# A change to a kernel

A Trainium2 kernel in Tile. Each change is traced through the code before it is run; then its result is given, and at the end why.

## The inputs

From the reference program:

~~~python
D_MODEL = 1024
BATCH = 1
SEQ = 256
DEPTH = 2
CTX_LEN = 256
GRID_W = 64
N_MIXERS = 2
D_FF = 4 * D_MODEL
S5_GROUP_CH = 16
S5_GROUPS = D_MODEL // S5_GROUP_CH
S5_STATE = 64
S5_DT_MIN = 1e-3
S5_DT_MAX = 1e-1
GDN_KEY_HEADS = 8
GDN_VALUE_HEADS = 16
GDN_HEAD_DIM = 128
GDN_QK_DIM = GDN_KEY_HEADS * GDN_HEAD_DIM
GDN_V_DIM = GDN_VALUE_HEADS * GDN_HEAD_DIM
GDN_CHUNK = 64
GDN_CONV = 5
GDN_IN_DIM = 2 * GDN_QK_DIM + 2 * GDN_V_DIM + 4 * GDN_VALUE_HEADS
N_S5_LAYERS = (DEPTH + 1) // 2
N_GDN_LAYERS = DEPTH // 2
NORM_EPS = 1e-6
kernel_name = 'hybrid_s5_gated_deltanet_dit'
~~~

The reference program's inputs, by name, type and shape:

~~~text
x: float32 [1, 256, 1024]
c: float32 [1, 1024]
ctx: float32 [1, 256, 1024]
c_ctx: float32 [1024]
ada_w: float32 [2, 1024, 6144]
ada_b: float32 [2, 6144]
norm1_w: float32 [2, 1024]
norm2_w: float32 [2, 1024]
mlp_w1: float32 [2, 1024, 4096]
mlp_w2: float32 [2, 4096, 1024]
s5_lam_re: float32 [1, 2, 64, 64]
s5_lam_im: float32 [1, 2, 64, 64]
s5_log_dt: float32 [1, 2, 64]
s5_b_re: float32 [1, 2, 64, 64, 16]
s5_b_im: float32 [1, 2, 64, 64, 16]
s5_c_re: float32 [1, 2, 64, 16, 64]
s5_c_im: float32 [1, 2, 64, 16, 64]
s5_d: float32 [1, 1024]
s5_w_glu: float32 [1, 1024, 2048]
gdn_w_in: float32 [1, 1024, 6208]
gdn_conv_w: float32 [1, 5, 4096]
gdn_a_log: float32 [1, 2, 16]
gdn_dt_bias: float32 [1, 2, 16]
gdn_onorm_w: float32 [1, 128]
gdn_w_out: float32 [1, 2048, 1024]
final_norm_w: float32 [1024]
~~~

## The kernel

This version passes the check below. Parts that the changes do not touch are left out, as marked.

~~~python
from contextlib import ExitStack
import numpy as np
import concourse.bass as bass
import concourse.tile as tile
from concourse import mybir
from concourse._compat import with_exitstack
F32 = mybir.dt.float32
F32R = mybir.dt.float32r
F16 = mybir.dt.float16
BF16 = mybir.dt.bfloat16
AF = mybir.ActivationFunctionType
OP = mybir.AluOpType
class Clock:
# ... lines 14 to 31 left out
    def region(self, ap):
        lo = ap.offset
        if len(ap.ap):
            row = ap.ap[0][0]
            lo = lo % row if row > 0 and str(ap.space) != "MemoryType.DRAM" else 0
        hi = a = lo
# ... lines 38 to 54 left out
    def ready(self, ap):
        t = self.access(ap)
        lo, hi = self.region(ap)
        for a, b, e, *_ in self.wr.get(ap.tensor.name, ()):
            if a <= hi and lo <= b:
                t = max(t, e)
        return t
    def later(self, ap, eng):
        t = 0.0
        lo, hi = self.region(ap) if eng != "tensor" else (0, 1 << 30)
        for L in (self.wr, self.rd):
            for x in L.get(ap.tensor.name, ()):
                if x[0] <= hi and lo <= x[1]:
# ... lines 68 to 89 left out
    def done(self, ap, t, write, eng=None, start=0.0):
# ... lines 91 to 93 left out
        if write:
            lo, hi = self.region(ap)
            self.note(self.wr.setdefault(ap.tensor.name, []), lo, hi, t, eng, start)
        elif self.fill:
            self.note(self.rd.setdefault(ap.tensor.name, []), *self.region(ap), t, eng, start)
    def note(self, w, lo, hi, t, eng, start):
        if self.fill:
            for x in w:
                if lo <= x[0] and x[1] <= hi and x[3] == eng:
                    t, start = max(t, x[2]), max(start, x[4])
        w[:] = [x for x in w if x[0] < lo or x[1] > hi or self.fill and x[3] != eng][-24:] + [(lo, hi, t, eng, start)]
# ... lines 105 to 116 left out
    def shift(self, d):
# ... lines 118 to 120 left out
        for x in (self.wr, self.rd):
            for n in x:
                x[n] = [(lo, hi, t + d, eng, start + d) for lo, hi, t, eng, start in x[n]]
# ... lines 124 to 137 left out
    def issue(self, eng, op, args, kw):
# ... lines 139 to 155 left out
        else:
# ... lines 157 to 181 left out
            else:
                psum = any(bass.MemoryType.PSUM in str(x.space) for x in ins)
                extra = sum(hasattr(kw.get(k), "ap") for k in ("scale", "bias"))
# ... lines 185 to 264 left out
        self.gen, self.prio, self.after, self.eng = gen, prio, [a for a in after if a], eng
# ... lines 266 to 269 left out
    while live and not (until and all(t.end is not None for t in until)):
# ... lines 271 to 321 left out
def host_layout(i):
# ... lines 323 to 333 left out
    def rows(v):
        return v.reshape(2, 8, 2, 4, 64).transpose(2, 4, 0, 1, 3).reshape(128, 64)
    lam = [rows(a[n][0]) for n in ("s5_lam_re", "s5_lam_im")]
    lam.append(rows(np.broadcast_to(a["s5_log_dt"][0][:, :, None], (2, 64, 64))))
# ... lines 338 to 377 left out
class K:
    def __init__(self, ctx, tc, ins, outs):
        self.tc, self.nc, self.I, self.O = tc, Timed(tc), ins, outs
# ... lines 381 to 383 left out
        self.row = self.pool(ctx, "row", 2)
# ... lines 385 to 391 left out
    def pool(self, ctx, name, bufs, **kw):
        return ctx.enter_context(self.tc.tile_pool(name=name, bufs=bufs, **kw))
    def bank(self, name, tag="bank", **kw):
# ... lines 395 to 397 left out
    def rpow(self, ss, n, scale):
        nc = self.nc
        m = self.row.tile([128, n], F32, name="ms")
        nc.vector.tensor_scalar(m, ss, scale, EPS, op0=OP.mult, op1=OP.add)
# ... lines 402 to 404 left out
    def ada_init(self, pool):
# ... lines 406 to 409 left out
        nc.scalar.activation(th, cc, AF.Tanh, scale=0.5)
# ... lines 411 to 430 left out
    def ada(self, l, b, pool):
# ... lines 432 to 452 left out
        row = pool.tile([128, 512], F32, name="arow", tag="adab", bufs=1)
        nc.scalar.copy(row, acc)
# ... lines 455 to 462 left out
        for v in range(2):
            dst = self.mcol[l][:, 2 * b + v].rearrange("p s (j q) -> p j q s", j=2)
            nc.scalar.copy(dst, src[:, v, :, :, :, 0])
        yield
    def ada_steps(self, l, b, pool):
        ld, mm = self.ada_load(l, b), self.ada(l, b, pool)
        for kt in range(8):
# ... lines 470 to 472 left out
            next(mm)
            next(mm)
            yield
        for _ in mm:
            yield
    def s5_powers(self, lam):
        nc = self.nc
        W = 64
# ... lines 481 to 499 left out
        def exp_parts(x):
            th = t()
            nc.scalar.activation(th, x, AF.Tanh, scale=1.0 / 16)
# ... lines 503 to 529 left out
        sn, cs, sh = t(), t(), t()
        nc.scalar.activation(sn, ang, AF.Sin)
        nc.scalar.activation(cs, carg, AF.Sin)
        nc.scalar.activation(sh, ang, AF.Sin, scale=0.5)
# ... lines 534 to 543 left out
        tt(mag, cs, OP.mult, ar)
# ... lines 545 to 556 left out
        mr = tt(em, cs, OP.mult)
# ... lines 558 to 619 left out
    def s5_w(self, b):
# ... lines 621 to 625 left out
        for d in range(2):
            yield from self.Wslots.take()
            tmp = self.bank("wtmp", "scan", bufs=1).rearrange("p (g t c) -> p g t c", g=8, t=4)
            W = self.W[b, d] = E.tile([128, 8, 8, 16], F32, name="W", bufs=NW)
            self.mul_bc(nc.vector, W, tmp, eb[:, :, :, d], bc[:, :, d], d == 0)
            nc.scalar.copy(W0[:, d, 0:8], W[:, :, 7 if d == 0 else 0])
# ... lines 632 to 634 left out
    def s5_in(self, b):
        nc = self.nc
        for d in range(2):
            Sin = []
            for q in range(2):
# ... lines 640 to 644 left out
                nc.scalar.copy(s.rearrange("p a b -> p (a b)"), tp)
# ... lines 646 to 661 left out
            if d == 0:
                nc.scalar.copy(C[:, :, :, 1:32], xv[:, :, :, 0:31])
                nc.scalar.copy(L, xv[:, :, :, 31:63])
            else:
                nc.scalar.copy(C[:, :, :, 0:31], xv[:, :, :, 1:32])
                nc.scalar.copy(L[:, :, :, 0:31], xv[:, :, :, 33:64])
                nc.scalar.copy(L[:, :, :, 31:32], xv[:, :, :, 0:1])
# ... lines 669 to 674 left out
    def s5_v(self, b, Vv, eng, late):
# ... lines 676 to 685 left out
        nc.scalar.activation(C0, bc[:, 0], AF.Identity, scale=self.nsg)
# ... lines 687 to 695 left out
    def s5_k(self, p, late):
# ... lines 697 to 700 left out
        for e in range(2):
# ... lines 702 to 715 left out
            nc.scalar.copy(strip[:, e], sp[:, 0:480])
# ... lines 717 to 728 left out
        for e in range(2):
# ... lines 730 to 737 left out
            nc.scalar.copy(self.yT[:, b], yp)
# ... lines 739 to 741 left out
    def s5_xn(self):
# ... lines 743 to 756 left out
        for s in range(2):
            for t in range(2):
                nc.scalar.activation(xn[:, :, s, t], xt[:, s, t].rearrange("p (g c) -> p g c", c=16), AF.Identity,
                                     scale=r[:, 2 * s + t:2 * s + t + 1])
# ... lines 761 to 767 left out
    def s5_u(self, pool):
# ... lines 769 to 781 left out
        nc.scalar.copy(md.rearrange("p a g s -> p a s g"), mp[:, 0:256].rearrange("p (a s g) -> p a s g", a=2, s=2))
# ... lines 783 to 790 left out
    def s5_scan(self, lo, hi):
        V = self.nc.vector
        for n in range(lo, hi):
            def at(n, swap=False):
                v = self.X[n // 32][:, :, :, 0]
                rs, ds, cs = v.ap[1][0], v.ap[2][0], 32
                n = n % 32
                return bass.AP(tensor=v.tensor, offset=v.offset + cs * n + (rs if swap else 0),
                               ap=[list(v.ap[0]), [-rs if swap else rs, 2], [ds + cs * (31 - 2 * n), 2], [1, 32]])
# ... lines 800 to 806 left out
    def s5_out(self, b, s):
        nc = self.nc
        Hs = self.late.tile([128, 2, 2, 4, 32], F32, name="Hs", bufs=NHS)
        for ri in range(2):
            for g2 in range(2):
                src = self.X[s][g2 * 64:g2 * 64 + 64, ri, :, :, 4 * b:4 * b + 4].rearrange("p d c g -> p d g c")
                (nc.vector.tensor_copy if (s and g2) else nc.scalar.copy)(Hs[ri * 64:ri * 64 + 64, :, g2], src)
# ... lines 814 to 873 left out
class K2(K):
    def wsplit(self, src, shape, eng, pin=False):
# ... lines 876 to 879 left out
        lo = self.wr.tile([128, 1024], F32R, name="wlo", tag="wlo", bufs=self.nlo)
        ops = [nc.scalar.copy(hi, raw), eng.tensor_tensor(lo, raw, hi.bitcast(F32), op=OP.subtract)]
# ... lines 882 to 885 left out
        return v(hi), v(lo)
# ... lines 887 to 891 left out
    def gate_bcast(self, l, vec, streams, scale, gates, name, tag=None, pool=None, row=None, late=False):
        nc = self.nc
        b, h = divmod(vec, 2)
        row = row if row is not None else (pool or gates).tile([128, 512], F32, name=name + "r", **(dict(tag="Hs" if pool is self.late else "hf", bufs=2) if pool else {}))
        nc.sync.dma_start(row, self.arow[l, b])
        out = {}
        for s in streams:
            sel = (C_SELX, C_SELC)[s]
            g = out[s] = gates.tile([128, 1024], F32, name=f"{name}{s}", **(dict(tag=name) if pool else {}))
            for jj in range(2):
# ... lines 902 to 905 left out
                if late:
                    self.pin(i)
                    self.pin(nc.scalar.mul(o, ps, scale))
                else:
                    nc.vector.tensor_scalar(o, ps, scale, None, op0=OP.mult)
# ... lines 911 to 917 left out
    def split_out(self, h, hi, lo, eng):
        self.nc.scalar.copy(hi, h)
        eng.tensor_tensor(lo, h, hi.bitcast(F32), op=OP.subtract)
# ... lines 921 to 932 left out
    def norm_cols(self, pool, tp, x, dg, mod, s, out, t, half, eng, acts=(1, 3)):
# ... lines 934 to 941 left out
        for q in range(4):
            a, b = [m[:, s, 4 * half + q:4 * half + q + 1] for m in mod]
            if q in acts:
                nc.scalar.activation(hf[:, q], tp[:, q * 128:q * 128 + 128], AF.Identity, scale=a, bias=b)
# ... lines 946 to 956 left out
    def w_split(self, blocks):
        nc = self.nc
        for _, shape, *dst in blocks:
# ... lines 960 to 965 left out
            hi, lo = dst or [self.wr.tile([128, 1024], F32R, name=n, tag=n, bufs=self.nhi) for n in ("whi", "wlo")]
            nc.scalar.copy(hi, raw)
            n = 4 if self.loeng[0] is self.loeng[1] is nc.gpsimd else 2
            for j in range(n):
                h = slice(j * 1024 // n, (j + 1) * 1024 // n)
                self.loeng[2 * j // n].tensor_tensor(lo[:, h], raw[:, h], hi[:, h].bitcast(F32), op=OP.subtract)
            self.wslot.give()
            (self.wout if dst else self.wq).append([t.rearrange("p (a b) -> p a b", a=shape[0]) for t in (hi, lo)])
# ... lines 974 to 979 left out
    def y_split(self, s, b):
# ... lines 981 to 984 left out
        nc.scalar.copy(nat(self.yh), src)
# ... lines 986 to 988 left out
    def glu(self, s, pool):
# ... lines 990 to 992 left out
        for cg in range(4):
# ... lines 994 to 1007 left out
            for i in range(2):
                th = self.gl.tile([128, 256], F32, name="gth", bufs=2)
                nc.scalar.activation(th, ps[i][:, 256:512], AF.Tanh, scale=0.5)
                m = self.gl.tile([128, 256], F32, name="gm", bufs=2)
                nc.vector.scalar_tensor_tensor(m, th, 1.0, ps[i][:, 0:256], op0=OP.add, op1=OP.mult)
                cs = slice(cg * 256, cg * 256 + 256)
                x = self.xr[2 * s + i][:, cs]
                nc.gpsimd.tensor_tensor(m, m, g1[:, cs], op=OP.mult)
                nc.vector.tensor_tensor(x, x, m, op=OP.add)
    def mlp(self, pool, hh, hl, xr, gate, order, done):
# ... lines 1018 to 1021 left out
        def second(g, h1):
            h1h, h1l = h1
            ws = self.stream.get(4)
            for t in order:
                for dh in range(2):
                    ps = self.bank("w2")
                    for ft in range(4):
                        wh, wl = ws[ft]
                        sl = slice(t * 128, t * 128 + 128)
                        cs = slice(dh * 512, dh * 512 + 512)
                        self.mm3(ps, h1h[:, ft, sl], h1l[:, ft, sl], wh[:, 0, cs], wl[:, 0, cs], ft == 0, ft == 3, nt == 2 and g == 7)
                    a = pool.tile([128, 512], F32, name="ma", bufs=2)
                    nc.vector.tensor_tensor(a, ps, gate[t][:, cs], op=OP.mult)
                    (nc.gpsimd if g < 7 else nc.vector).tensor_tensor(xr[t][:, cs], xr[t][:, cs], a, op=OP.add)
# ... lines 1036 to 1078 left out
    def final(self, pool, xl, t):
# ... lines 1080 to 1089 left out
        for h in range(2):
            c = slice(512 * h, 512 * h + 512)
            if h == 0:
                nc.scalar.activation(y[:, c], z[:, c], AF.Identity, scale=r)
# ... lines 1094 to 1096 left out
def s5_phase(ctx, k):
    nc = k.nc
    with ExitStack() as cs:
        ck, ce = ExitStack(), ExitStack()
        k.ps = cs.enter_context(k.tc.tile_pool(name="ps5", bufs=4, space=bass.MemoryType.PSUM))
        k.mid = mid = k.pool(ck, "mid", 1, side="right")
        k.long = k.pool(cs, "long", 1)
# ... lines 1104 to 1110 left out
        def ecs(b):
# ... lines 1112 to 1120 left out
            nc.scalar.copy(k.ec[b].rearrange("p a b c d -> p (a b c d)"), p)
# ... lines 1122 to 1159 left out
        more = [(0, 1), (0, 2)]
# ... lines 1161 to 1171 left out
        for b, after in ((0, []), (1, []), (2, []), (3, [0]), (4, [1]), (7, [2])):
# ... lines 1173 to 1185 left out
        k.late = k.pool(cs, "late", 1, reuse_waits="tile")
# ... lines 1187 to 1194 left out
            V[b] = T(vgen(b), 1, [V[4], Ec[b]], "gpsimd")
        for p in range(NV // 2, 4):
            Kk[p] = T(k.s5_k(p, mid), 2, [V[2 * p + 1]], "tensor")
        for b in range(8):
            outs.append(T(k.s5_out(b, 0), 1, [Kk[b // 2], scan[0]] + outs[-1:], "tensor"))
        rest = drive(k.clock, rest + scan + [V[b] for b in range(NV, 8)] + [Kk[p] for p in range(NV // 2, 4)] + outs,
                     until=outs + scan + [a1, a2, lds])
        ck.close()
        k.clock.behind["vector"] = k.laststep.name
        res = k.pool(ctx, "res", 1, side="right", reuse_waits="tile")
        xr = [res.tile([128, 1024], F32, name=f"xr{t}") for t in range(4)]
        for t in range(4):
            nc.sync.dma_start(xr[t], k.I["ctx" if t < 2 else "x"][t % 2 * 128:t % 2 * 128 + 128])
        cg = ctx.enter_context(ExitStack())
        k.glu_init(k.pool(cg, "glu", 1, side="right", reuse_waits="tile"), xr)
        blocks = [(k.I["w_glu"][cg, t], (2, 512)) for s in range(2) for cg in range(4) for t in range(4)]
        ld, sp = T(k.w_load(blocks), 0, [], "sync"), T(k.w_split(blocks), 0, [], "scalar")
        ys = [[], []]
        for b in range(8):
            ys[0].append(T(k.y_split(0, b), 0, [], "scalar"))
        for b in range(8):
            outs.append(T(k.s5_out(b, 1), 1, [Kk[b // 2], scan[1]] + outs[-1:], "tensor"))
            ys[1].append(T(k.y_split(1, b), 0, [outs[-1]], "scalar"))
        glu = T(k.glu(0, k.late), 4, [], "tensor")
        rest = drive(k.clock, rest + outs + ys[0] + ys[1] + [glu, ld, sp], until=ys[1] + [glu])
    return xr, cg, rest
NEG = -1e30
M_INC, M_U, M_A, M_ID, M_OFF, M_G, NCONST2 = 0, 128, 256, 896, 960, 1024, 1026
NPR, NT, NQK, NCH, NHI, NRB, LZ = 1, 2, 4, 3, 2, 3, 2
NEARLY = 10
MS = (0, 1, 1, 0, 2, 3, 3, 2)
GDN0 = 803.4465179647354
def host_consts2():
    c = np.zeros((128, NCONST2), np.float32)
    p = np.arange(128) % 64
    J, I = p[:, None], np.arange(64)[None, :]
    for d in range(2):
        c[:, M_INC + 64 * d:M_INC + 64 * d + 64] = np.where((I >= J, I <= J)[d], 0.0, NEG)
        a, b = (J, I) if d == 0 else (I, J)
        c[:, M_U + 64 * d:M_U + 64 * d + 64] = (I == J) | ((a % 2 == 0) & (b == a + 1))
        i, j = (J, I) if d == 0 else (I, J)
        for n, s in enumerate((2, 4, 8, 16, 32)):
            m = (i // (2 * s) == j // (2 * s)) & (i % (2 * s) >= s) & (j % (2 * s) < s)
            o = M_A + 64 * (5 * d + n)
            c[:, o:o + 64] = m | (I == J)
    c[:, M_ID:M_ID + 64] = I == J
    c[:, M_OFF:M_OFF + 64] = -1.0 * (I != J)
    r = np.arange(128)
    c[:, M_G] = np.where(r % 32 >= 16, 0.0, np.where(r < 64, -1.0, 1.0))
    c[:, M_G + 1] = (r % 32 < 16) & (r >= 64)
    return c
def host_layout2(i):
    out = host_weights(i)
    out["consts2"] = np.ascontiguousarray(host_consts2(), dtype=np.float32)
    return out
class K3(K2):
    def gdn_init(self, pool):
        nc, V, G = self.nc, self.nc.vector, self.nc.gpsimd
        P = self.g = pool
        c2 = self.c2 = P.tile([128, NCONST2], F32, name="c2")
        nc.sync.dma_start(c2, self.I["consts2"])
        self.cw = P.tile([128, 32, 5], F32, name="cw")
        nc.sync.dma_start(self.cw, self.I["conv"])
        self.onh = P.tile([128, 1], F32, name="on")
        nc.sync.dma_start(self.onh, self.I["onorm"])
        self.pp, self.npp = [], 0
        for n in range(2):
            t = P.tile([128, 524], F32, name=f"pp{n}")
            self.pin(G.memset(t, 0.0))
            self.pp.append(t)
        self.id16 = P.tile([128, 64], F16, name="id16")
        self.pin(G.tensor_copy(self.id16, c2[:, M_ID:M_ID + 64]))
        self.idm2 = P.tile([128, 128], F16, name="idm2")
        self.pin(G.tensor_scalar(self.idm2, self.ident, -2.0, None, op0=OP.mult))
        self.id1k = P.tile([128, 64], F32, name="id1k")
        self.pin(G.tensor_scalar(self.id1k, c2[:, M_ID:M_ID + 64], 1024.0, None, op0=OP.mult))
        V.tensor_scalar(self.cw, self.cw, 0.5, None, op0=OP.mult)
        V.tensor_scalar(self.onh, self.onh, 0.5, None, op0=OP.mult)
        self.nb, self.lo = [], []
        for n in range(2):
# ... lines 1275 to 1281 stand in the diff
        self.pslots, self.nproj = [Slots(NPR), Slots(1)], 0
# ... lines 1283 to 1289 stand in the diff
        return bass.AP(tensor=v.tensor, offset=v.offset, ap=[list(v.ap[0]), [2 * ms, 2], [-ms, 2], [1, n]])
    def gdn_gates(self, tmp, o):
        nc, V, G = self.nc, self.nc.vector, self.nc.gpsimd
        P, c2 = self.g, self.c2
        gc = tmp.tile([128, 2], F32, name="gc")
        nc.sync.dma_start(gc, self.I["gcol"])
        ps, slot = o.pop("ps"), o.pop("slot")
        room = iter(("ub0", "ub1", "ub0", "ub1", "ub0", "ub1", "N", "N"))
        def t():
            tag = next(room)
            return (self.gb.tile([128, 512], F32, name="gt", tag=tag) if tag == "N" else
                    self.gw.tile([128, 512], F32, name="gt", tag=tag, bufs=NRB))
        gs, gm = c2[:, M_G:M_G + 1], c2[:, M_G + 1:M_G + 2]
        s, a, e = t(), t(), t()
        V.tensor_scalar(s, ps, gs, gc[:, 0:1], op0=OP.mult, op1=OP.add)
        slot.give()
        V.scalar_tensor_tensor(a, s, -1.0, s, op0=OP.mult, op1=OP.max)
        nc.scalar.activation(e, a, AF.Exp, scale=-1.0)
        yield
        z, z2 = t(), t()
        q, r = a, t()
        V.tensor_scalar(z, e, 2.0, None, op0=OP.add)
        V.reciprocal(z, z)
        V.tensor_tensor(z, z, e, op=OP.mult)
        V.tensor_tensor(z2, z, z, op=OP.mult)
        yield
        V.tensor_scalar(r, z2, 2.0 / 15, None, op0=OP.mult)
        for k in (13, 11, 9, 7, 5, 3):
            V.scalar_tensor_tensor(r, r, 2.0 / k, z2, op0=OP.add, op1=OP.mult)
        yield
        V.scalar_tensor_tensor(q, r, 2.0, z, op0=OP.add, op1=OP.mult)
        V.scalar_tensor_tensor(q, s, 0.0, q, op0=OP.max, op1=OP.add)
        ea = tmp.tile([128, 1], F32, name="ea")
        self.pin(nc.scalar.activation(ea, gc[:, 1:2], AF.Exp))
        co = tmp.tile([128, 1], F32, name="co")
        V.tensor_scalar(ea, ea, 1.0, None, op0=OP.add)
        V.tensor_tensor(ea, ea, gm, op=OP.mult)
        V.tensor_tensor(co, gs, ea, op=OP.subtract)
        lg = e
        V.tensor_scalar(lg, q, co, None, op0=OP.mult)
        GR = z2
        V.tensor_copy(GR[0:64], lg[0:64])
        m = z
        for d in range(2):
            r = slice(64 + 32 * d, 96 + 32 * d)
            G.memset(m[r], 1.0)
            G.memset(m[r, (0 if d == 0 else 63):512:64], 0.0)
            f = lambda x: x[r] if d == 0 else bass.AP(tensor=x.tensor, offset=x[r].offset + 511, ap=[list(x[r].ap[0]), [-1, 512]])
            V.tensor_tensor_scan(f(GR), f(m), f(lg), 0.0, op0=OP.mult, op1=OP.add)
        self.grd = self.dram.tile([2, 16, 512], F32, name="grd")
        for d in range(2):
            for h2 in range(2):
                r = 64 + 32 * d + h2
                dst = bass.AP(tensor=self.grd.tensor, offset=self.grd.offset + 8192 * d + 64 * h2, ap=[[1024, 8], [128, 8], [1, 64]])
                nc.sync.dma_start(dst, GR[r:r + 16:2].rearrange("p (c i) -> p c i", i=64))
        yield
        tp = self.tr("gtp")
        for b in range(4):
            nc.tensor.transpose(tp[:, b * 128:b * 128 + 128], GR[:, b * 128:b * 128 + 128], self.ident)
        lp = self.tr("glp")
        for k in range(8):
            for d in range(2):
                c = k if d == 0 else (3 - k if k < 4 else 11 - k)
                last = c * 64 + (63 if d == 0 else 0)
                o = k * 32 + d * 16
                nc.tensor.matmul(lp[:, o:o + 16], GR[64:128, last:last + 1].to_broadcast([64, 128]),
                                 self.ident[64:128, 64 + 32 * d:64 + 32 * d + 16], start=(k == 0 and d == 0), stop=(k == 7 and d == 1),
                                 skip_group_check=True)
        gt = t().rearrange("p (a b c d) -> p a b c d", a=4, b=2, c=2)
        V.tensor_copy(gt.rearrange("p a b c d -> p (a b c d)"), tp)
        gl = t()[:, 0:256].rearrange("p (a b c) -> p a b c", a=8, b=2)
        V.tensor_copy(gl.rearrange("p a b c -> p (a b c)"), lp[:, 0:256])
        self.gp = P.tile([128, 4, 2, 16], F32, name="gpn")
        V.tensor_tensor(self.gp, gt[:, :, 1, :, 0:16], gt[:, :, 0, :, 0:16], op=OP.subtract)
        self.egl = P.tile([128, 8, 2, 16], F32, name="egl")
        nc.scalar.activation(self.egl, gl, AF.Exp)
        gn = tmp.tile([128, 4, 2, 16], F32, name="gn")
        V.tensor_copy(gn, gt[:, :, 1, :, 0:16])
        self.egs = P.tile([128, 4, 2, 16], F32, name="egs")
        self.vsc = P.tile([128, 4, 2, 16], F32, name="vsc")
        pr = lambda x: x.rearrange("p (a b) h -> p a b h", a=2)
        glv = gl.rearrange("p (k e) d h -> p k e d h", e=2)
        for par in range(2):
            h = slice(64 * par, 64 * par + 64)
            for eo in range(2):
# ... lines 1375 to 1377 left out
                V.tensor_tensor(pr(self.vsc[h, :, eo]), pr(glv[h, :, eo, d]), src(self.gp), op=OP.subtract)
        nc.scalar.activation(self.egs, self.egs, AF.Exp)
        nc.scalar.activation(self.vsc, self.vsc, AF.Exp)
        self.egs = self.egs.rearrange("p a b h -> p (a b) h")
        self.neg = P.tile([128, 8, 16], F32, name="neg")
        G.tensor_scalar(self.neg, self.egs, -1.0, None, op0=OP.mult)
        self.vsc = self.vsc.rearrange("p a b h -> p (a b) h")
        yield
    def gdn_proj(self, streams, out):
# ... lines 1387 to 1392 left out
        ps = self.bank("proj", "pr", bufs=NPR) if slot is self.pslots[0] else self.cb[-self.pslots.index(slot)]
# ... lines 1394 to 1402 left out
    def conv_silu(self, st, ct, lat_only, out):
# ... lines 1404 to 1414 left out
        if not lat_only:
            nc.scalar.copy(pp[:, 2:258], ps[:, 0:256])
        nc.scalar.copy(latv(pp), seg(ps[:, 0:256] if lat_only else ps[:, 256:512]))
        slot.give()
        a, b = (260 if lat_only else 2), 522
        nc.scalar.activation(acc[:, a:b], pp[:, a:b], AF.Identity, scale=w(2))
# ... lines 1421 to 1436 left out
    def post_qk(self, p, q, st, ps):
        nc, V = self.nc, self.nc.vector
        W = self.gw
        nb, name = (4, 2)[q], "kq"[q]
# ... lines 1441 to 1447 left out
        for b in range(nb):
            nc.tensor.transpose(tp[:, b * 128:b * 128 + 128], fc[:, b * 128:b * 128 + 128], self.ident)
        kn = st[name + "n"] = W.tile([128, nb, 128], F32, name=name + "n", bufs=1 if q else NQK)
        nc.scalar.copy(kn.rearrange("p a b -> p (a b)"), tp[:, 0:nb * 128])
# ... lines 1452 to 1454 left out
        ss = W.tile([128, nb], F32, name=name + "ss")
        rs = W.tile([128, nb], F32, name=name + "rs")
        sq = W.tile([128, 128], F32, name="sq", bufs=1)
        for b in range(nb):
            nc.scalar.activation(sq, kn[:, b], AF.Square, accum_out=ss[:, b:b + 1])
        V.tensor_scalar(ss, ss, EPS, None, op0=OP.add)
        nc.gpsimd.tensor_tensor(rs, ss, self.mhalf[:, 0:nb], op=OP.pow)
# ... lines 1462 to 1464 left out
        for b in range(nb):
            nc.scalar.activation(kn[:, b], kn[:, b], AF.Identity, scale=rs[:, b:b + 1])
        yield
        tp = self.tr("kTp")
        for b in range(nb):
            nc.tensor.transpose(self.placed(tp[:, b // 2 * 256:b // 2 * 256 + 256], b % 2), kn[:, b], self.ident)
        kt = st[name + "t"] = W.tile([128, 2 * nb, 64], F32, name=name + "t", bufs=NQK)
        nc.scalar.copy(kt.rearrange("p a b -> p (a b)"), tp[:, 0:nb * 128])
        yield
    def prep_kk(self, p, st):
        nc, V = self.nc, self.nc.vector
        W = self.gw
# ... lines 1477 to 1489 left out
        nc.scalar.copy(kqs.rearrange("p a b -> p (a b)"), kk[:, 256:384])
        yield
    def post_v(self, p, h2, st, ps):
        nc, V = self.nc, self.nc.vector
        W = self.gw
# ... lines 1495 to 1501 left out
        nc.scalar.copy(vs, t.rearrange("p (a b) -> p a b", a=4))
        self.fslot.give()
        yield
    def post_z(self, p, h2, st, ps):
# ... lines 1506 to 1509 left out
        nc.scalar.activation(th, z[:, 0:256], AF.Tanh, scale=0.5)
# ... lines 1511 to 1513 left out
    def gdn_t(self, p, d, st):
        nc, V, G = self.nc, self.nc.vector, self.nc.gpsimd
        W, B, c2 = self.gw, self.gb, self.c2
        tb = lambda name: self.bank(name, f"t{d}", bufs=1)
        B8 = lambda x: x.rearrange("p (c i) -> p c i", i=64)
        B42 = lambda x: x.rearrange("p (m h i) -> p m h i", m=4, h=2)
        mask = lambda n: c2[:, n:n + 64].unsqueeze(1).to_broadcast([128, 8, 64])
        halves = [slice(0, 64), slice(64, 128)]
        X = B.tile([128, 512], F32, name="X")
        for h in halves:
            src = bass.AP(tensor=self.grd.tensor, offset=self.grd.offset + (8 * d + p) * 1024 + 2 * h.start,
                          ap=[[0, 64], [256, 4], [1, 128]])
            nc.sync.dma_start(X[h].rearrange("p (m e) -> p m e", m=4), src)
        yield
        G.tensor_tensor(B8(X), B8(X), mask(M_INC + 64 * d), op=OP.add)
        V.tensor_tensor(B42(X), B42(X), self.gp[:, :, d, 2 * p:2 * p + 2].unsqueeze(3).to_broadcast([128, 4, 2, 64]), op=OP.subtract)
        nc.scalar.activation(X, X, AF.Exp)
        yield
        N = B.tile([128, 512], F32, name="N")
        V.tensor_tensor(B42(N), B42(X), st["kks"].unsqueeze(2).to_broadcast([128, 4, 2, 64]), op=OP.mult)
        G.tensor_tensor(B8(N), B8(N), mask(M_ID), op=OP.add)
        yield
        ibd = st["ibd", d] = W.tile([128, 2, 2, 64], F32, name=f"ibd{d}", bufs=NRB)
        U = B.tile([128, 512], F16, name="U", tag=f"U{d}")
        V.tensor_tensor(B8(U), B8(N), mask(M_U + 64 * d), op=OP.mult)
        nb, lo = self.nb[d], self.lo[d]
        for h in halves:
            nc.scalar.copy(nb[h, :, h], B8(N)[h])
        yield
        for h in halves:
            G.tensor_tensor(lo[h, :, h], B8(N)[h], nb[h, :, h], op=OP.subtract)
        G.tensor_tensor(ibd, B42(X)[:, 2:4], st["kqs"].unsqueeze(2).to_broadcast([128, 2, 2, 64]), op=OP.mult)
        def bd(out, l, r, first, last):
            for b in range(8):
                cs = slice(64 * b, 64 * b + 64)
                nc.tensor.matmul(out[:, cs], l[:, b], r[:, cs], start=first and b == 0, stop=last and b == 7, skip_group_check=True)
        def quad(out, l, r):
            for b in range(8):
                cs = slice(64 * b, 64 * b + 64)
                for h in halves:
                    nc.tensor.matmul(out[h, cs], l[h, cs], r[h, cs] if r is not self.id16 else r[h], start=b == 0, stop=b == 7, skip_group_check=True)
        for n in range(5):
            T = B.tile([128, 512], F16, name="T", tag=f"T{d}", bufs=1)
            V.transpose(T, U)
            yield
            ap = tb("ap")
            bd(ap, nb, T, True, True)
            A = B.tile([128, 512], F16, name="A", tag=f"A{d}", bufs=1)
            V.tensor_tensor(B8(A), B8(ap), mask(M_A + 64 * (5 * d + n)), op=OP.mult)
            yield
            up = tb("up")
            quad(up, A, U)
            U = B.tile([128, 512], F16, name="U", tag=f"U{d}")
            nc.scalar.copy(U, up)
            yield
        tp = tb("tp")
        quad(tp, U, self.id16)
        T0 = B.tile([128, 512], F16, name="T0", tag=f"T{d}", bufs=1)
        nc.scalar.copy(T0, tp)
        yield
        ep = tb("ep")
        bd(ep, nb, T0, True, False)
        bd(ep, lo, T0, False, False)
        nc.tensor.matmul(ep, self.idm2, T0, start=False, stop=True, skip_group_check=True)
        E = B.tile([128, 512], F16, name="E", tag=f"A{d}", bufs=1)
        V.scalar_tensor_tensor(B8(E), B8(ep), 1024.0, self.id1k.unsqueeze(1).to_broadcast([128, 8, 64]), op0=OP.mult, op1=OP.add)
        yield
        wp = tb("wp")
        quad(wp, E, U)
        U1 = B.tile([128, 512], F16, name="U1", tag=f"T{d}", bufs=1)
        V.scalar_tensor_tensor(U1, wp, 1.0 / 1024, U, op0=OP.mult, op1=OP.add)
        yield
        wp = tb("wp")
        quad(wp, E, U1)
        u = W.tile([128, 512], F32, name=f"ub{d}", bufs=NRB)
        V.scalar_tensor_tensor(u, wp, 1.0 / 1024, U, op0=OP.mult, op1=OP.add)
        st["ub", d] = B42(u)
        yield
    def gdn_chain(self, p, h2, st):
        nc, V = self.nc, self.nc.vector
# ... lines 1594 to 1600 stand in the diff
        new = lambda name, shape, bufs=1: W.tile(shape, F32, name=f"{name}{x}", bufs=bufs)
        mm = lambda o, l, r: nc.tensor.matmul(o, l, r, start=True, stop=True, skip_group_check=True)
        S = None
        for n in range(8):
            cs = (n, 3 - n if n < 4 else 11 - n)
            rows = [slice(64 * (c % 2), 64 * (c % 2) + 64) for c in cs]
            ms, lat = MS[n], n >= 4
            if S is None:
                r0 = vs[:, ms]
            else:
                for d in range(2):
                    mm(ks[rows[d]], kt[:, cs[d]], S[:, d])
                r0 = new("r0", [128, 128])
                V.scalar_tensor_tensor(r0, ks, col(self.neg, n), vs[:, ms], op0=OP.mult, op1=OP.add)
                if lat:
                    qs = self.tr("qs")[:, 0:128]
                    for d in range(2):
                        mm(qs[rows[d]], qt[:, cs[d] - 4], S[:, d])
                yield
            for d in range(2):
# ... lines 1621 to 1628 stand in the diff
            if lat:
                oa = oacc[:, ms - 2]
                if n < 6:
                    nc.scalar.activation(oa, qs, AF.Identity, scale=col(self.egs, n))
                else:
                    V.scalar_tensor_tensor(oa, qs, col(self.egs, n), oa, op0=OP.mult, op1=OP.add)
                vn = new("vn", [128, 128])
# ... lines 1636 to 1654 stand in the diff
                                               op0=OP.mult, op1=OP.add)
                S = Sn
                yield
            if lat:
                op = self.tr("op")[:, 0:128]
                for d in range(2):
                    mm(op[rows[d]], st["ibd", d][rows[d], cs[d] // 2 - 2, h2], vn[rows[d]])
                V.tensor_tensor(oa, oa, op, op=OP.add)
                yield
    def gdn_read(self, p, st, heads=(0, 1), keep=None):
        nc, V = self.nc, self.nc.vector
        W = self.gw
        n = len(heads)
        oss = W.tile([128, n, 2], F32, name="oss")
        on = W.tile([128, n, 2, 128], F32, name="onb", bufs=1)
        for i, h2 in enumerate(heads):
            for m in range(2):
                nc.scalar.activation(on[:, i, m], st["o", h2][:, m], AF.Square, accum_out=oss[:, i, m:m + 1])
        yield
        orr = self.rpow(oss.rearrange("p a b -> p (a b)"), 2 * n, 1.0 / 128)
        yield
        for i, h2 in enumerate(heads):
            for m in range(2):
                nc.scalar.activation(on[:, i, m], st["o", h2][:, m], AF.Identity, scale=orr[:, 2 * i + m:2 * i + m + 1])
            self.oslot[(2 * p + h2) % NCH].give()
        yield
        t = self.tr("ot")
        for m in range(2):
            for i in range(n):
                nc.tensor.transpose(self.placed(t[:, 256 * i:256 * i + 256], m), on[:, i, m], self.ident)
        for i, h2 in enumerate(heads):
            yo = W.tile([128, 256], F32, name="yo", bufs=1)
            V.scalar_tensor_tensor(yo, t[:, 256 * i:256 * i + 256], self.onh, st["zs", h2], op0=OP.mult, op1=OP.mult)
            if keep is None:
                nc.sync.dma_start(self.od[2 * p + h2], yo)
            else:
                yield
                keep[2 * p + h2] = self.o_split(yo, (("kks", 2), (("qc", "qn")[h2], 1)))
        yield
    def o_split(self, o, room=(("cacc", 2), ("cth", 2))):
        oh, ol = [self.gw.tile([128, 256], F32R, name=n, tag=t, bufs=b) for n, (t, b) in zip(("oh", "ol"), room)]
        self.nc.scalar.copy(oh, o)
        self.oeng.tensor_tensor(ol, o, oh.bitcast(F32), op=OP.subtract)
        return oh, ol
    def placed(self, v, m):
        return bass.AP(tensor=v.tensor, offset=v.offset + 128 * m, ap=[list(v.ap[0]), [64 * (2 * (m ^ 1) + 1 - 2 * m), 2], [1, 64]])
    def gdn_out(self, h, keep):
        nc = self.nc
        if h not in keep:
            yield from self.fslot.take()
        while not self.wq:
            yield HOLD
        wh, wl = self.wq.pop(0)
        if h == 0:
            self.wo = [self.tr("wo"), self.bank("wo", "t0", bufs=1), self.bank("wo", "t1", bufs=1), self.bank("wo", "pr", bufs=NPR)]
        if h in keep:
            oh, ol = keep[h]
        else:
            o = self.gw.tile([128, 256], F32, name="of", tag="fc")
            nc.sync.dma_start(o, self.od[h])
            yield
            oh, ol = self.o_split(o)
            yield
        for t in range(2):
            sl = slice(t * 128, t * 128 + 128)
            for dh in range(2):
                self.mm3(self.wo[2 * t + dh], oh[:, sl], ol[:, sl], wh[:, dh], wl[:, dh], h == 0, h == 15, h == 15)
            if t:
                if h not in keep:
                    self.fslot.give()
                self.hslot.give()
            yield
    def gdn_result(self, pool, sc, h1):
        nc, V = self.nc, self.nc.vector
        row = lambda name, n: self.row.tile([128, n], F32, name=name, bufs=2)
        cols = lambda dh: slice(dh * 512, dh * 512 + 512)
        m = {}
        def gated(t, dh):
            x = m[t, dh] = pool.tile([128, 512], F32, name="wom", bufs=4)
            self.pin(V.tensor_tensor(x, self.wo[2 * t + dh], self.g3[:, cols(dh)], op=OP.mult))
        def added(t, dh):
            x = self.xl[t][:, cols(dh)]
            self.pin(V.tensor_tensor(x, x, m[t, dh], op=OP.add))
            self.half_squares(self.xl[t], xn[t], ss[t], dh)
        def root(t):
            nc.gpsimd.tensor_tensor(r[t], ms[t], self.mhalf[:, 0:1], op=OP.pow)
        def diag(t):
            nc.gpsimd.tensor_scalar(dg[t], self.ident, r[t], None, op0=OP.mult)
        xn = [pool.tile([128, 1024], F32, name="xn", bufs=2) for _ in range(2)]
        dg = [pool.tile([128, 128], F32, name="dg", bufs=2) for _ in range(2)]
        ss, ms, r = [row("ss2", 2) for _ in range(2)], [row("ms1", 1) for _ in range(2)], [row("rstd1", 1) for _ in range(2)]
        pin = lambda t, i: None if t else self.pin(i)
        mean = lambda t, dh: pin(t, self.half_mean(ss[t], ms[t], dh))
        for dh in range(2):
            gated(0, dh)
            added(0, dh)
        self.g4 = self.gate_bcast(1, 5, (0,), 1.0, self.end, "g4", "t", late=True)[0]
        gated(1, 0)
        mean(0, 0)
        gated(1, 1)
        mean(0, 1)
        root(0)
        added(1, 0)
        diag(0)
        added(1, 1)
        for half in range(2):
            for t in range(2):
                tp = self.bank("ntp", f"t{t}", bufs=1) if half else self.cb[t]
                self.norm_cols(pool, tp, self.xl[t], dg[t], (sc, self.mcol[1][:, 3]), 0, h1, t, half,
                               V, ((3,), (1, 3))[half])
                if half == t == 0:
                    mean(1, 0)
                    mean(1, 1)
                    root(1)
                    diag(1)
    def tail_init(self, hp, end):
        self.xl = [end.tile([128, 1024], F32, name=f"xl{t}") for t in range(2)]
        for t in range(2):
            self.nc.sync.dma_start(self.xl[t], self.xd[t])
        yield
        self.g3 = self.gate_bcast(1, 2, (0,), 1.0, end, "g3", "t", row=self.pp[0][:, 0:512])[0]
# ... lines 1776 to 1782 stand in the diff
        full, lat = (None,), (1,)
        I, T = self.I, Task
        st, blocks, pj, tasks, o = [dict() for _ in range(8)], [], [], [], {}
        ago = lambda L, n: L[-n] if len(L) >= n else []
        tt, ch, rd, zz, fl, qq = [], [], [], [], [], []
        keep, self.oeng = {}, self.nc.gpsimd
        def proj(src, cols, prio, out):
            blocks.append((src, (8, 128)))
            pj.append(T(self.gdn_proj(cols, out), prio, pj[-1:], "tensor"))
            tasks.append(pj[-1])
            return pj[-1]
        def queries(p):
            x = {}
            j = proj(I["w_in"][p], lat, 4, x)
            qq.append(T(self.post_qk(p, 1, st[p], x), 3, [j] + ago(ch, NQK), "scalar"))
            tasks.append(qq[-1])
        def gates(p):
            zz.append([])
            for h2 in range(2):
                x = {}
                j = proj(I["w_in"][8 + 2 * p + h2], lat, 4, x)
                zz[p].append(T(self.post_z(p, h2, st[p], x), 3, [j] + ago(rd, 2), "scalar"))
            tasks.extend(zz[p])
        def read(p):
            if p < 7:
                rd.append([T(self.gdn_read(p, st[p]), 2, ch[p] + zz[p], "gpsimd")])
            else:
                rd.append([T(self.gdn_read(p, st[p], (h2,), keep), 2, [ch[p][h2], zz[p][h2]] + rd[p - 1], "gpsimd") for h2 in range(2)])
            tasks.extend(rd[p])
        kq = []
        def keys(p):
            x = {}
            j = proj(I["w_in"][24 + p], full, 4, x)
            kq.append(T(self.post_qk(p, 0, st[p], x), 3, [j] + ago(ch, NQK), "scalar"))
            tasks.append(kq[-1])
        def gate():
            j = proj(I["w_gate"], (1, 0), 0, o)
            g.append(T(self.gdn_gates(tmp, o), 0, [j], "vector"))
            g.append(j)
        g = []
        for c in "qqg":
            {"q": lambda: queries(len(qq)), "k": lambda: keys(len(kq)), "g": gate}[c]()
        g, j = g
        def alone():
            self.loeng = (self.nc.gpsimd,) * 2
            yield
        tasks.append(T(alone(), 0, [j], "gpsimd"))
        zero = T(self.gdn_zero(), 3, [j], "gpsimd")
        tasks += [g, zero]
        gates(0)
        for p in range(8):
            if len(kq) <= p:
                keys(p)
            k = kq[p]
            if len(qq) <= p:
                queries(p)
            kk = T(self.prep_kk(p, st[p]), 3, [k, qq[p]] + ago(tt, 2), "tensor")
            v = []
            for h2 in range(2):
                x = {}
                j = proj(I["w_in"][32 + 2 * p + h2], full, 4, x)
                v.append(T(self.post_v(p, h2, st[p], x), 3, [j] + ago(ch, NRB), "scalar"))
            tt.append([T(self.gdn_t(p, d, st[p]), 1, [g, zero, kk] + ago(tt, 1)[d:d + 1] + ago(ch, NRB), "gpsimd") for d in range(2)])
            for h2 in range(2):
                fl.append(T(self.gdn_chain(p, h2, st[p]), 0, tt[p] + [v[h2]] + ([fl[-NCH]] if len(fl) >= NCH else []), "tensor"))
            ch.append(fl[-2:])
            tasks += [kk] + v + tt[p] + ch[p]
            if p >= LZ:
                if p > LZ:
                    gates(p - LZ)
                read(p - LZ)
        for p in range(8 - LZ, 8):
            gates(p)
            read(p)
        blocks += [(I["w_out"][h], (2, 512)) for h in range(16)]
        wo = [pj[-1]]
        for h in range(16):
            wo.append(T(self.gdn_out(h, keep), 5, wo[-1:] + (rd[7][h - 14:h - 13] if h > 13 else rd[h // 2]) + tt[7], "tensor"))
        tasks += wo[1:]
        self.wout = []
# ... lines 1863 to 1882 left out
def tile_backbone(ctx, tc, *args):
# ... lines 1884 to 1886 left out
    I = ins
# ... lines 1888 to 1892 left out
    cp = ctx.enter_context(ExitStack())
    k.ps = cp.enter_context(k.tc.tile_pool(name="ps0", bufs=5, space=bass.MemoryType.PSUM, reuse_waits="tile"))
# ... lines 1895 to 1927 left out
    cp.close()
    cp = ctx.enter_context(ExitStack())
    k.ps = cp.enter_context(k.tc.tile_pool(name="ps1", bufs=1, space=bass.MemoryType.PSUM, reuse_waits="tile"))
# ... lines 1931 to 1940 left out
    with ExitStack() as c2:
# ... lines 1942 to 1945 left out
        cp.close()
# ... lines 1947 to 1973 left out
~~~

## The check

Each version is built for the chip and then run in the instruction-level simulator with its race detector on. The run must end, and the outputs must be finite and agree with the reference within bounds. A version can fail by a data race, a semaphore race, a deadlock, NaN or inf, wrong values, a read of memory that it has not written, or a refusal by the build. The simulator fills memory that was never written with NaN and refuses most reads of bytes that still belong to an earlier tile. Tile gives a tile its slot at its first write; tiles of one tag take their slots in the order in which the code first writes them, while other ready work may be reordered; a deadlock over slots is found when the kernel is built. The race detector takes semaphore waits and drains, with what follows from them, as order. Queue order serves between TensorE's matmuls and transposes, except in the row-tile case below; on another engine it does not order a compute instruction's write after an earlier compute instruction's read, whatever the distance. It also counts as data races, when nothing orders them, two engines on one PSUM bank and 32-partition quadrant, reads included; two matmuls from different row tiles of one tiling mode into one bank and quadrant; and two Pool instructions in which different Q7 cores both read or both write the same 16 partitions, the cores being counted from each operand's start partition. A wait on an engine's compute instruction covers its earlier compute instructions. Most reads of SBUF or PSUM bytes last written under another tensor's name are refused, padding included.

## Change 1, to the kernel above

~~~diff
--- before.py
+++ after.py
@@ -1275,7 +1275,7 @@
             for L, name in ((self.nb, "nb"), (self.lo, "lo")):
                 L.append(P.tile([128, 8, 128], F16, name=f"{name}{n}"))
         self.cb = [self.bank(f"c{n}", f"c{n}", bufs=1) for n in range(3)]
-        self.cp = [(b[:, 0:128], b[:, 128:256], b[:, 256:384]) for b in self.cb] + [tuple(b[:, 384:512] for b in self.cb)]
+        self.cp = [tuple(self.cb[n][:, 128 * x:128 * x + 128] for n in (2, 0, 1)) for x in range(NCH)]
         self.nhi, self.loeng = NHI, (G, V)
         self.wslot, self.hslot, self.wq = Slots(4), Slots(NHI), []
         self.cslot, self.fslot = Slots(2), Slots(2)
@@ -1283,7 +1283,7 @@
         self.oslot = [Slots(1) for _ in range(NCH)]
         self.v2 = []
         for x in range(NCH):
-            self.v2.append([P.tile([128, 2, 128], F32, name=f"v2{x}{n}") for n in range(2)])
+            self.v2.append([P.tile([128, 128], F32, name=f"v2{x}{n}") for n in range(2)])
     def swapped(self, x, h, d, n):
         v = x[h, 1, d]
         ms = x.ap[1][0]
@@ -1594,7 +1594,7 @@
         W = self.gw
         kt, qt, kn, vs = st["kt"], st["qt"], st["kn"], st["vs", h2]
         x = (2 * p + h2) % NCH
-        ks, *kv = self.cp[x]
+        ks, *kvs = self.cp[x]
         vp = ks
         hd = 2 * p + h2
         col = lambda x, n: x[:, n, hd:hd + 1]
@@ -1621,8 +1621,7 @@
                 mm(vp[rows[d]], st["ub", d][rows[d], cs[d] // 2, h2], r0[rows[d]])
             if n < 7:
                 v2 = self.v2[x][n % 2]
-                for d in range(2):
-                    nc.scalar.activation(v2[rows[d], d], vp[rows[d]], AF.Identity, scale=self.vsc[rows[d], n, hd:hd + 1])
+                nc.scalar.activation(v2, vp, AF.Identity, scale=col(self.vsc, n))
             if n == 4:
                 yield from self.oslot[x].take()
                 oacc = st["o", h2] = new("oa", [128, 2, 128])
@@ -1636,19 +1635,13 @@
                 nc.scalar.copy(vn, vp)
             yield
             if n < 7:
-                if x < 3:
-                    kvw = self.cb[x][:, 128:384]
-                    mm(kvw, kn[:, ms], v2.rearrange("p d e -> p (d e)"))
-                else:
-                    for d in range(2):
-                        mm(kv[d], kn[:, ms], v2[:, d])
+                kv = [kvs[c % 2] for c in cs]
+                for d in range(2):
+                    mm(kv[d], kn[rows[d], ms], v2[rows[d]])
                 Sn = new("S", [128, 2, 128], 2)
                 if S is None:
-                    if x < 3:
-                        nc.scalar.copy(Sn.rearrange("p d e -> p (d e)"), kvw)
-                    else:
-                        for d in range(2):
-                            nc.scalar.copy(Sn[:, d], kv[d])
+                    for d in range(2):
+                        nc.scalar.copy(Sn[:, d], kv[d])
                 else:
                     for d in range(2):
                         V.scalar_tensor_tensor(Sn[:, d], S[:, d], self.egl[:, n, d, hd:hd + 1], kv[d],
@@ -1776,7 +1769,7 @@
         yield
         self.end = end
     def gdn_zero(self):
-        for t in self.nb + self.lo + [t for v in self.v2 for t in v]:
+        for t in self.nb + self.lo:
             self.pin(self.nc.gpsimd.memset(t, 0.0))
             yield
     def gdn_phase(self, tmp, gb, hp, new):
~~~

### Trace

1. The diff, hunk by hunk.
- `self.cp`: chain x now gets columns 128x:128x+128 of banks `cb[2]`, `cb[0]`, `cb[1]` (tags c2, c0, c1). Before, it had three column blocks of its own bank `cb[x]`.
- `self.v2`: tiles shrink from [128, 2, 128] to [128, 128] F32, two per chain.
- `ks, *kvs`: `ks` and `vp` lie in c2, `kvs[0]` in c0, `kvs[1]` in c1.
- The `v2` activation: one ScalarE instruction over 128 partitions replaces two over 64.
- The `kv` matmuls: two K=64 matmuls replace one K=128, N=256 matmul. At n=0 two ScalarE copies replace one.
- `gdn_zero`: the `v2` memsets are dropped.

2. Indices. NCH=3, so x is 0..2 and the columns are 0:128, 128:256, 256:384, inside the 512 fp32 columns of a bank. The fourth entry of `cp` is gone, and `x = (2 * p + h2) % NCH` never reaches 3.

The loop, with `cs = (n, 3 - n if n < 4 else 11 - n)`:
- n=0: cs=(0,3), rows 0:64 and 64:128, kv=(c0,c1).
- n=1: cs=(1,2), rows 64:128 and 0:64, kv=(c1,c0).
- n=3: cs=(3,0), kv=(c1,c0).
- n=4: cs=(4,7), kv=(c0,c1).
- n=6: cs=(6,5), kv=(c0,c1).
- n=7: no `kv` matmul is issued.

The two parities always differ. So of the `kv` matmuls c0 only receives those whose operands start at partition 0, and c1 only those starting at partition 64.

3. Values. The old matmul contracted `kn[:, ms]` over 128 rows against `v2[:, d]`, where only `rows[d]` was meant to be non-zero. The new `mm(kv[d], kn[rows[d], ms], v2[rows[d]])` contracts those same 64 rows.

Did the old `v2[:, d]` stay zero outside `rows[d]`? The tile `v2[x][n % 2]` is picked by the parity of n, and `rows[d]` depends only on that parity, so it did, and the sums match.

The scale `col(self.vsc, n)` is `vsc[:, n, hd:hd+1]`, the union of the two old slices `vsc[rows[d], n, hd:hd+1]`. The `V.scalar_tensor_tensor(Sn[:, d], ..., kv[d]` line finds `kv` rebound with direction d at index d. The numbers are unchanged.

4. Unwritten reads after the memsets go. `nc.scalar.activation(v2, vp, ...)` writes all 128 partitions × 128 columns of `v2` before the matmuls read it. Its source `vp` is filled by the two `mm(vp[rows[d]], ...)`, whose rows cover 0:128. Each `kv[d]` has M=128 (the free size of `kn[rows[d], ms]`), so all 128 partitions are written before the copy or the VectorE read. `gdn_zero` still yields for the four `nb` and `lo` tiles, and `gdn_t` still waits on `zero`. Every new read has a writer under its own name.

5. Operand legality. The stationary and moving operands both start at `rows[d].start`, 0 or 64, and the output starts at partition 0. That agrees with the tile-position rule in the Trainium skill, "TensorE: Matmul & The Clock Gate". The activation reads PSUM and writes SBUF with a [128,1] SBUF scale. The VectorE update has one PSUM tensor input. SBUF use falls, and the PSUM tags are the same three.

6. Written-bits with three chains in one bank. `mm` sets `start=True, stop=True` every time. Another chain's start clears bits over the bank, not data, and no chain matmul accumulates. Shared banks cannot change a sum.

7. Row tiles in c0 and c1. Can matmuls of one tiling mode from different row tiles meet in one bank and quadrant? The `kv` mode is 64 rows × 128 columns. By step 2, c0 sees row tile 0 only and c1 row tile 64 only, from every chain. Queue order covers two writes from the same row tile. `kvs[c % 2]` closes this.

8. Row tiles in c2. The `ks` matmuls have K=128 (`kt[:, cs[d]]`, `S[:, d]`) and a 64-partition output. The `vp` matmuls have K=64, with operands at `rows[d]` and output at `rows[d]`. So row tile 0 writes quadrants 0–1 and row tile 64 writes quadrants 2–3, in every chain and every n. Within the 64×64 mode a quadrant always gets the same row tile. The `ks` matmuls are a different tiling mode, which the check's row-tile rule does not pair with these.

9. Two engines on one bank. This is the new exposure. Chain 0's VectorE read of `ks` (c2, 0:128) can be ready together with chain 1's matmul into c2, 128:256, or chain 2's ScalarE read of `vp`. The Trainium skill, "PSUM — Partial Sum Buffer", warns that disjoint columns of one bank and quadrant still collide, reads against reads included.

Does anything order them? All three column blocks are slices of one tile, made once by `self.bank(f"c{n}", f"c{n}", bufs=1)`. Tile serializes any same-bank pair of two engines within one tensor with semaphores. TensorE-to-TensorE pairs are left to queue order, and steps 7 and 8 cover those. The same holds for `nc.scalar.copy(Sn[:, d], kv[d])` and the VectorE update against another chain's matmul in c0 or c1. Sharing costs overlap, not order.

10. Other users of `cb`. `gdn_proj` may take `self.cb[-self.pslots.index(slot)]`. With `pslots` of length 2 and the slot not the first, the index is -1, bank c2, now the `ks`/`vp` bank of all chains.

Could an open projection group in c2 be cut by a chain's start? Before the change chain x=2 used c2 (head 2, pair p=1). Now chain 0 uses it too, one pair earlier. The lines that choose the slot (1387–1392) are left out.

What the printed lines show: `pj` chains the projection tasks one after another. The first chain needs `tt[0]` and `v[0]`, which come after the two query projections, the gate projection, two `gates(0)` projections, the key projection and its value projection. So an early use of c2 among those ends before any chain begins. A later use cannot be established from printed lines.

`gdn_result` uses `cb[t]` for the norm transposes after `wo` is complete, which follows every `rd` and so every chain.

11. Waits and cycles. The removed memsets carried the first write of `v2`. That first write now comes from the activation. Each `v2{x}{n}` has its own name, so no slot is contended. On ScalarE the activation's overwrite of `v2` at n+2 follows the matmul read at n through Tile's write-after-read wait. At n=0 the two copies write disjoint halves of `Sn` and read different banks. The added bank waits follow the order in which the code is traced, so they point backwards and by themselves form no cycle. The `Slots` takes and gives are untouched.

12. Weighing. No fault is certain on the printed lines. Values match (step 3), reads are covered (step 4), and row tiles are kept apart by parity (steps 7, 8). The riskiest new access is the pair `mm(kv[d], kn[rows[d], ms], v2[rows[d]])` into banks shared by three chains. It is closed by `kv = [kvs[c % 2] for c in cs]` and by each bank being one tile. The remaining doubts are a projection into c2 overlapping a chain, which hangs on unprinted lines, and the bank-level waits across chains. The forecast is a pass.

Verdict before the run: it passes the check (chance of passing: 80 in 100).

### Result

The version passed the check. It also gave the right result on a Trainium2 chip.

## Why change 1 passed

A near version failed with a data race:

~~~text
PsumBankConflict: PSUM bank conflict (core 0): PE WRITE(c0_6466) and the earlier PE WRITE(c0_6466) both use PSUM bank 0, partitions 0-31, and nothing orders them: the earlier instruction is PE instruction #4676 and engine PE is only synchronized with PE instructions through #4657. PSUM collision: two Tensor Engine matmuls from different row tiles (stationary operands at SBUF partitions 0 and 64, tiling mode 64x128) write the same PSUM bank quadrant (partitions 0-127 and 0-127) without ordering. The PE array runs different row tiles of one tiling mode concurrently; on trn2 this is NRT error 1004 (PSUM_COLLISION) at 4 or more fp32 columns per matmul and silently wrong sums at 1-2 columns.
[cut]
~~~

From that version to this one:

~~~diff
--- before.py
+++ after.py
@@ -1276,5 +1276,5 @@
                 L.append(P.tile([128, 8, 128], F16, name=f"{name}{n}"))
         self.cb = [self.bank(f"c{n}", f"c{n}", bufs=1) for n in range(3)]
-        self.cp = [(b[:, 0:128], b[:, 128:256], b[:, 256:384]) for b in self.cb] + [tuple(b[:, 384:512] for b in self.cb)]
+        self.cp = [tuple(self.cb[n][:, 128 * x:128 * x + 128] for n in (2, 0, 1)) for x in range(NCH)]
         self.nhi, self.loeng = NHI, (G, V)
         self.wslot, self.hslot, self.wq = Slots(4), Slots(NHI), []
@@ -1595,5 +1595,5 @@
         kt, qt, kn, vs = st["kt"], st["qt"], st["kn"], st["vs", h2]
         x = (2 * p + h2) % NCH
-        ks, *kv = self.cp[x]
+        ks, *kvs = self.cp[x]
         vp = ks
         hd = 2 * p + h2
@@ -1636,9 +1636,11 @@
             yield
             if n < 7:
+                kv = [kvs[c % 2] for c in cs]
                 for d in range(2):
                     mm(kv[d], kn[rows[d], ms], v2[rows[d]])
                 Sn = new("S", [128, 2, 128], 2)
                 if S is None:
-                    nc.scalar.copy(Sn.rearrange("p d e -> p (d e)"), self.cb[x][:, 128:384])
+                    for d in range(2):
+                        nc.scalar.copy(Sn[:, d], kv[d])
                 else:
                     for d in range(2):
~~~

The weakest place is `mm(kv[d], kn[rows[d], ms], v2[rows[d]])`. It now contracts 64 rows, so the two directions are row tiles at partitions 0 and 64, and each writes all 128 output partitions. The rule stands in the message and in the Trainium skill, "PSUM — Partial Sum Buffer": different row tiles of one tiling mode may not write one bank and quadrant unordered, and queue order does not separate them.

The near version kept `ks, *kv = self.cp[x]` with blocks `b[:, 128:256]` and `b[:, 256:384]` of one bank. Its message names two PE writes into `c0_6466`, stationary operands at partitions 0 and 64, mode 64x128: likely this pair, both outputs of chain 0 in c0.

The new `self.cp` puts the two outputs in c0 and c1. `kv = [kvs[c % 2] for c in cs]` picks the bank by the same parity that sets `rows`, so c0 takes only row tile 0 and c1 only row tile 64, at every n and from all three chains. Choosing by d instead would alternate row tiles in a bank between n=0 and n=1 (not run).

The original kernel shared one bank safely because its single matmul over `kn[:, ms]` contracted 128 rows against the zero-filled `v2`, one row tile.

The trace in hindsight. The deciding step was 7, built on the parity count in step 2: `kvs[c % 2]` gives each bank one row tile, the very rule the near version broke. No step but one sentence of step 10 is found at fault.

Step 10 rested on left-out lines, the slot choice in `gdn_proj`; its claim that an early c2 use ends before any chain begins does not follow from the printed lines. They put those projections before the first chain, but the `after` lists that lead to that chain do not name `post_qk` of the pair-1 queries or the two `post_z` tasks of pair 0, which take the outputs of three of them. Step 3 took the layout of `vsc` from the old slices.

The simulator pass settles both open doubts for this build: no projection into c2 raced with or cut a chain, and the bank-level waits across chains formed no cycle. The chip run separately gave the right result.

To carry over. When a change cuts a matmul's contraction from 128 to 64 partitions, list for every trip and every caller which bank and quadrants each row tile writes. Check that no bank quadrant receives both row tiles of that tiling mode with only queue order between them.
